# A change to a kernel

A Trainium2 kernel in raw Bass. Each change is traced through the code before it is run; then its result is given, and at the end why.

## The inputs

From the reference program:

~~~python
D_MODEL = 1024
BATCH = 1
SEQ = 256
DEPTH = 2
N_A_LAYERS = DEPTH // 2
N_B_LAYERS = DEPTH - N_A_LAYERS
RMS_EPS = 1e-6
RWKV_HEAD = 64
RWKV_HEADS = D_MODEL // RWKV_HEAD
LORA_DECAY = 64
LORA_AAA = 64
LORA_MV = 32
LORA_GATE = 160
LNX_EPS = 64e-5
ATT_HEAD = 64
HEADS_PER_GROUP = D_MODEL // ATT_HEAD
DILATED_GROUPS = ((128, 1), (512, 4), (2048, 16))
N_GROUPS = len(DILATED_GROUPS)
BLOCK = 128
ROPE_THETA = 10000.0
Q_WIDTH = N_GROUPS * HEADS_PER_GROUP * ATT_HEAD
O_WIDTH = HEADS_PER_GROUP * ATT_HEAD
D_FF = -(-8 * D_MODEL // (3 * 256)) * 256
kernel_name = "yoco_rwkv7_dilated_window_hybrid"
_drawn_inputs = setup_inputs
def setup_inputs(seed: int = 0) -> dict:
    key = jax.random.key(seed)
    ks = iter(jax.random.split(key, 64))
    D, NA, NB = D_MODEL, N_A_LAYERS, N_B_LAYERS
    nrm = lambda shape, scale: jax.random.normal(next(ks), shape, jnp.float32) * scale
    gain = lambda shape: 1.0 + nrm(shape, 0.02)
    return {
        "x": nrm((BATCH, SEQ, D), 1.0),
        "a_norm_g": gain((NA, D)),
        "a_mu": jax.random.uniform(next(ks), (NA, 6, D), jnp.float32),
        "a_w_r": nrm((NA, D, D), D ** -0.5),
        "a_w_k": nrm((NA, D, D), D ** -0.5),
        "a_w_v": nrm((NA, D, D), D ** -0.5),
        "a_w0": jax.random.uniform(next(ks), (NA, D), jnp.float32, -6.5, -1.5),
        "a_w1": nrm((NA, D, LORA_DECAY), D ** -0.5),
        "a_w2": nrm((NA, LORA_DECAY, D), 0.1 * LORA_DECAY ** -0.5),
        "a_a0": nrm((NA, D), 0.1),
        "a_a1": nrm((NA, D, LORA_AAA), D ** -0.5),
        "a_a2": nrm((NA, LORA_AAA, D), 0.5 * LORA_AAA ** -0.5),
        "a_v0": nrm((NA - 1, D), 0.1),
        "a_v1": nrm((NA - 1, D, LORA_MV), D ** -0.5),
        "a_v2": nrm((NA - 1, LORA_MV, D), 0.5 * LORA_MV ** -0.5),
        "a_g1": nrm((NA, D, LORA_GATE), D ** -0.5),
        "a_g2": nrm((NA, LORA_GATE, D), LORA_GATE ** -0.5),
        "a_k_k": 0.85 + nrm((NA, D), 0.05),
        "a_k_a": 1.0 + nrm((NA, D), 0.05),
        "a_r_k": -0.04 + nrm((NA, RWKV_HEADS, RWKV_HEAD), 0.02),
        "a_lnx_g": gain((NA, D)),
        "a_lnx_b": nrm((NA, D), 0.01),
        "a_w_o": nrm((NA, D, D), D ** -0.5),
        "kv_norm_g": gain((D,)),
        "w_kv": nrm((D, 2 * Q_WIDTH), D ** -0.5),
        "k_norm_g": gain((N_GROUPS, ATT_HEAD)),
        "b_norm_g": gain((NB, D)),
        "b_w_q": nrm((NB, D, Q_WIDTH), D ** -0.5),
        "b_q_norm_g": gain((NB, N_GROUPS, ATT_HEAD)),
        "b_w_o": nrm((NB, O_WIDTH, D), O_WIDTH ** -0.5),
        "f_norm_g": gain((DEPTH, D)),
        "f_w_gu": nrm((DEPTH, D, 2 * D_FF), D ** -0.5),
        "f_w_down": nrm((DEPTH, D_FF, D), D_FF ** -0.5),
    }
def setup_inputs(seed=0):
    import zlib
    import numpy as np
    out = dict(_drawn_inputs(seed))
    spreads = {}
    factors = {'a_w1': 8.0,
     'a_w2': 8.0,
     'a_lnx_g': 5.291,
     'a_lnx_b': 8.0,
     'kv_norm_g': 8.0,
     'k_norm_g': 8.0,
     'b_norm_g': 8.0,
     'b_q_norm_g': 8.0,
     'f_norm_g': 2.877}
    for name, (base, spread) in spreads.items():
        noise = np.random.default_rng([zlib.crc32(name.encode()), seed]).standard_normal(out[name].shape)
        drawn = base * np.exp(spread * noise) if base else spread * noise
        out[name] = __import__('jax').numpy.asarray(drawn.astype(out[name].dtype))
    for name, factor in factors.items():
        out[name] = (out[name] * factor).astype(out[name].dtype)
    return out
~~~

## The kernel

This version passes the check below. Parts that the changes do not touch are left out, as marked.

~~~python
import math
import numpy as np
import concourse.bass as bass
from concourse import mybir
from contextlib import ExitStack
F32 = mybir.dt.float32
I32 = mybir.dt.int32
F32R = mybir.dt.float32r
ALU = mybir.AluOpType
ACT = mybir.ActivationFunctionType
AX = mybir.AxisListType
P = 128
D, T = 1024, 256
KT, RT = D // P, T // P
HD = 64
LW, LG = 64, 160
FF = -(-8 * D // (3 * 256)) * 256
NF = FF // P
GROUPS = ((128, 1), (512, 4), (2048, 16))
NG = len(GROUPS)
KAPPA = math.exp(-0.5)
RMS_EPS, LNX_EPS = 1e-6, 64e-5
LEVELS = 7
NEG = -1e30
SCALE = HD ** -0.5
ROWS = ["mu0", "mu1", "mu2", "mu3", "mu4", "mu5", "w0", "a0", "k_k", "k_a", "r_k", "lnx_g", "lnx_b"]
NR = len(ROWS)
# ... lines 28 to 57 left out
CONSTS = constants()
CAT = {}
# ... lines 60 to 63 left out
NCONST = _at
def program(nc, ins, out):
    ctx = ExitStack()
    with ctx:
        def sb(name, shape, dt=F32):
            return ctx.enter_context(nc.sbuf_tensor(name, shape, dt))
        def sem(name):
            return ctx.enter_context(nc.semaphore(name))
# ... lines 72 to 83 left out
        WORK = 28000
# ... lines 85 to 91 left out
        work = first.enter_context(nc.sbuf_tensor("work", [P, WORK], F32))
        def C(name):
            a, n = CAT[name]
            return cst[:, a:a + n]
        ident, halves = C("ident"), C("halves")
        class Carve:
            def __init__(self, at=0):
                self.at = at
            def take(self, size, pattern=None, **k):
                v = work[:, self.at:self.at + size]
                self.at += size
                assert self.at <= WORK, self.at
                return v.rearrange(pattern, **k) if pattern else v
        bank = [ctx.enter_context(nc.psum_tensor(f"bank{i}", [P, 512], F32)) for i in range(3)]
        wide = ctx.enter_context(nc.psum_tensor("wide", [P, 1024], F32))
        bank += [wide[:, 0:512], wide[:, 512:1024]]
        wide2 = ctx.enter_context(nc.psum_tensor("wide2", [P, 1024], F32))
        bank += [wide2[:, 0:512], wide2[:, 512:1024]]
        bank += [ctx.enter_context(nc.psum_tensor("bank7", [P, 512], F32))]
        bank = [b[:, :] for b in bank]
        names = {}
        def S(name):
            if name not in names:
                names[name] = sem(name)
            return names[name]
# ... lines 117 to 119 left out
        M = work[:, 0:8 * 512].rearrange("p (u m t) -> p u m t", u=8, m=4)
# ... lines 121 to 130 left out
        cg = Carve(gat)
        Us = cg.take(8 * P, "p (u t) -> p u t", u=8)
        Uc = cg.take(8 * HD, "p (u t) -> p u t", u=8)
        Tc = cg.take(8 * HD, "p (u t) -> p u t", u=8)
        over_X = cg.take(8 * P)
        Xc = over_X[:, 0:8 * HD].rearrange("p (u t) -> p u t", u=8)
        ar = cg.take(8 * P, "p (n c m t) -> p n c m t", n=2, c=2, m=2)
        sz = cg.take(512, "p (n t) -> p n t", n=2)
        sa = cg.take(512, "p (n t) -> p n t", n=2)
        Gs = cg.take(4 * 129, "p (q t) -> p q t", q=4)
        Gc = cg.take(4 * 129, "p (q t) -> p q t", q=4)
        E1 = cg.take(4 * 129, "p (q t) -> p q t", q=4)
        En = sz.rearrange("p n t -> p (n t)")
        kkr = over_X[:, 0:512].rearrange("p (n t) -> p n t", n=2)
        sq = cg.take(512, "p (n t) -> p n t", n=2)
        nrm = cg.take(512)
        rn = over_X[:, 512:1024]
        kn = cg.take(512)
        t1 = cg.take(512, "p (n t) -> p n t", n=2)
        kT_ = cg.take(512, "p (n t) -> p n t", n=2)
        rkr = cg.take(512, "p (n t) -> p n t", n=2)
        bb = sq.rearrange("p n t -> p (n t)")
        kP = cg.take(512, "p (n t) -> p n t", n=2)
        bP = cg.take(512, "p (n t) -> p n t", n=2)
        vT = cg.take(512)
        gT = cg.take(512)
        bv = nrm
        Vn = cg.take(512, "p (c n i) -> p c n i", c=2, n=2)
        kPn = cg.take(256, "p (n i) -> p n i", n=2)
        bPn = cg.take(256, "p (n i) -> p n i", n=2)
        Zs = cg.take(256)
        UUs = cg.take(512, "p (c n i) -> p c n i", c=2, n=2)
        St = cg.take(256, "p (n i) -> p n i", n=2)
        oc = kkr.rearrange("p n t -> p (n t)")
        osq = kn
        on = cg.take(512, "p (c n i) -> p c n i", c=2, n=2)
        yT = cg.take(512, "p (n t) -> p n t", n=2)
        scratch0 = work[:, WORK - D:WORK]
        levels = C("levels").rearrange("p (l t) -> p l t", l=LEVELS - 1)
        BLK = (slice(0, HD), slice(HD, P))
        NGRP = D // 256
        WO_BANKS = (0, 1, 2, 7)
        EARLY = 3
        first.close()
        second = ExitStack()
        def sb2(name, shape, dt=F32):
            return second.enter_context(nc.sbuf_tensor(name, shape, dt))
        wsp = sb2("wsp", [P, 2, 2, 3072], F32R)
        hsp = sb2("hsp", [P, 2, KT * T], F32R)
        asp = sb2("asp", [P, 2, 2, T], F32R)
        fhn = sb2("fhn", [P, RT, D])
        sg = sb2("sg", [P, 2, T])
        am = sb2("am", [P, T])
        squared = sb2("squared", [P, D])
        PASSES = ((0, 0), (0, 1), (1, 0))
        gus = [wsp[:, b, :, 0:2048].rearrange("p s (k m n) -> p s k m n", k=KT, m=2) for b in range(2)]
        dns = [wsp[:, b, :, 2048:3072] for b in range(2)]
        raw = [ring[:, b * 3072:(b + 1) * 3072] for b in range(2)]
        hparts = hsp[:, :, :].rearrange("p s (k t) -> p s k t", k=KT)
        second.close()
        def sbv(name, shape):
            h = sb(name, shape)
            return h[tuple(slice(0, n) for n in shape)]
        hkq = ctx.enter_context(nc.sbuf_tensor("hkq", [P, 2, 2, KT * T], F32R))
        kparts, qparts = (hkq[:, w, :, :].rearrange("p s (k t) -> p s k t", k=KT) for w in range(2))
        rot = sbv("rot", [P, 2, 2, RT, NG, HD])
        qkg = sbv("qkg", [P, 2, NG, HD])
        asq = sbv("asq", [P, 384])
        akn, am1, am2 = (sbv(n, [P, NG, 2, HD]) for n in ("akn", "am1", "am2"))
        used = 2 * 2 * KT * T + 8 * RT // 2 * NG * HD + 2 * NG * HD + 384 + 3 * NG * 2 * HD
        sb("to_hsp", [P, 2 * 2 * 3072 - used])
        oT = sbv("oT", [P, KT, T])
        once = sbv("once", [P, 4608])
        ahn, ahn2 = (once[:, w * RT * D:(w + 1) * RT * D].rearrange("p (r d) -> p r d", r=RT) for w in range(2))
        akr = once[:, 0:1536].rearrange("p (j n) -> p j n", j=4)
        pr1, pT1 = (once[:, 1536 * (i + 1):1536 * (i + 2)].rearrange("p (h n) -> p h n", h=2) for i in range(2))
        pr0 = rows[:, 0:768].rearrange("p (h n) -> p h n", h=2)
        turned_qk = sbv("turned_qk", [P, 2 * NG * T])
        kTt, qTt = (turned_qk[:, w * NG * T:(w + 1) * NG * T].rearrange("p (g t) -> p g t", g=NG) for w in range(2))
        Vs = sbv("Vs", [P, RT, 384])
        HALF = KT // 2 * NG * P
        UNITS, RAWS = 6, 3
        wpj = ctx.enter_context(nc.sbuf_tensor("wpj", [P, 2, 2, HALF], F32R))
        pT0 = sbv("pT0", [P, 2, 384])
        pr, pT = (pr0, pr1), (pT0, pT1)
        SCORES = ((bank[2][:, 0:384], bank[7][:, 0:384]), (wide[:, 0:768], wide2[:, 0:768]))
        OUT = (bank[2][:, 384:512], bank[7][:, 384:512])
        QK = ((bank[7], bank[2]), (bank[3], bank[5]))
        rawh = [ring[:, i * HALF:(i + 1) * HALF] for i in range(RAWS)]
        asm = gsm
        MS, MV, RS = ([asm[:, a:a + 6] for a in at] for at in ((16, 40), (24, 52), (32, 58)))
        wo_v = wmix[:, :, :].rearrange("p a (b n) -> p (a b) n", n=D)
        s_ident, s_const, s_rows, s_lora = S("ident_loaded"), S("const_loaded"), S("rows_loaded"), S("lora_loaded")
        s_x = [S(f"x{r}_loaded") for r in range(RT)]
        s_gain = [S("gain0_loaded"), S("gain1_loaded")]
        s_wm = [S(f"wmix{i}_loaded") for i in range(4)]
        s_l2 = S("lora2_loaded")
        s_gu = [S(f"gate_up{i}_loaded") for i in range(2)]
        s_dn = [S(f"down{i}_loaded") for i in range(2)]
        s_raw = [S(f"projection_weights{i}_loaded") for i in range(RAWS)]
        s_wo, s_qkg, s_out = S("wo_loaded"), S("qk_gains_loaded"), S("stored")
        block = ctx.enter_context(nc.Block())
        @block.sync
        def _(sp):
            for r in range(RT):
                sp.dma_start(x[:, r, :], ins["x"][0][r * P:(r + 1) * P, :]).then_inc(s_x[r], 16)
            def load_gain(i, src):
                sp.dma_start(gain[:, i, :], src.partition_broadcast(P)).then_inc(s_gain[i], 16)
            sp.dma_start(ident, ins["const"][:, 0:P]).then_inc(s_ident, 16)
            load_gain(0, ins["a_norm_g"][0])
            sp.dma_start(rows[0:NR, :], ins["rows"]).then_inc(s_rows, 16)
            for dst, n in ((w1s, "a_w1"), (a1s, "a_a1"), (g1s, "a_g1")):
                sp.dma_start(dst, ins[n][0].rearrange("(k p) n -> p k n", p=P)).then_inc(s_lora, 16)
            cols = [ins[n][0].rearrange("(k p) n -> p k n", p=P) for n in ("a_w_r", "a_w_k", "a_w_v")]
            wo_rows = ins["a_w_o"][0].rearrange("(g n p) d -> g p n d", p=P, n=2)
            def load_mix(it):
                for i, free in ((1, "pe_k"), (0, "pe_r"), (2, "pe_v")):
                    if it is not None:
                        sp.wait_ge(S(free), it)
                    c0 = 0 if it is None else it * 256
                    sp.dma_start(wmix[:, i, :].rearrange("p (k n) -> p k n", k=KT),
                                 cols[i][:, :, bass.ds(c0, 256)]).then_inc(s_wm[i], 16)
                    if it is None and i == 1:
                        sp.dma_start(cst[:, P:NCONST], ins["const"][:, P:NCONST]).then_inc(s_const, 16)
                if it is not None:
                    sp.wait_ge(S("pe_z"), it * 2)
                    sp.wait_ge(S("pe_g"), it)
                c0 = 0 if it is None else it * 256
                sp.dma_start(w2s[:, :], ins["a_w2"][0][:, bass.ds(c0, 256)]).then_inc(s_l2, 16)
                sp.dma_start(a2s[:, :], ins["a_a2"][0][:, bass.ds(c0, 256)]).then_inc(s_l2, 16)
                sp.dma_start(g2s[:, 0, :], ins["a_g2"][0][0:P, bass.ds(c0, 256)]).then_inc(s_l2, 16)
                sp.dma_start(g2s[0:LG - P, 1, :], ins["a_g2"][0][P:LG, bass.ds(c0, 256)]).then_inc(s_l2, 16)
                if it is not None:
                    sp.wait_ge(S("pe_wo"), it * 4)
                sp.dma_start(wmix[:, 3, :].rearrange("p (n d) -> p n d", n=2),
                             wo_rows[0 if it is None else it]).then_inc(s_wm[3], 16)
            load_mix(None)
            load_gain(1, ins["f_norm_g"][0])
            for it in range(1, NGRP):
                load_mix(it)
            def load_ffn(layer, f, b, n, first):
                gu = ins["f_w_gu"][layer].rearrange("(k p) (m n) -> p m k n", p=P, m=2)
                if not first:
                    sp.wait_ge(S("dve_gu_lo"), n)
                for m in range(2):
                    sp.dma_start(raw[b][:, 0:2048].rearrange("p (k m n) -> p k m n", k=KT, m=2)[:, :, m, :],
                                 gu[:, m, :, bass.ds(f * P, P)]).then_inc(s_gu[b], 16)
                if not first:
                    sp.wait_ge(S("dve_dn_lo"), n)
                sp.dma_start(raw[b][:, 2048:3072], ins["f_w_down"][layer][bass.ds(f * P, P), :]).then_inc(s_dn[b], 16)
            def ffn(layer):
                base = layer * NF
                for b in range(2):
                    load_ffn(layer, b, b, None, True)
                with sp.Fori(1, NF // 2) as i:
                    for b in range(2):
                        done = i * 2 + (base + b - 1)
                        load_ffn(layer, i * 2 + b, b, done, False)
            ffn(0)
            sp.wait_ge(S("dve_hn"), 2 * RT)
            load_gain(0, ins["kv_norm_g"])
            load_gain(1, ins["b_norm_g"][0])
            kvw = ins["w_kv"].rearrange("(k p) (m g n) -> p m k g n", p=P, m=2, g=NG)
            qw = ins["b_w_q"][0].rearrange("(k p) (g n) -> p k g n", p=P, g=NG)
            srcs = [kvw[:, 0], qw, kvw[:, 1]]
            def load_half(p, u, fresh):
                if not fresh:
                    sp.wait_ge(S("dve_w_lo"), p * UNITS + (u + 1 - RAWS))
                c0 = p * P
                k0 = u % 2 * (KT // 2)
                for g in range(NG):
                    sp.dma_start(rawh[u % RAWS].rearrange("p (k g n) -> p k g n", g=NG, n=P)[:, :, g, :],
                                 srcs[u // 2][:, k0:k0 + KT // 2, g, bass.ds(c0, P)]).then_inc(s_raw[u % RAWS], 16)
            sp.wait_ge(S("dve_gu_lo"), NF)
            sp.wait_ge(S("dve_dn_lo"), NF)
# ... lines 306 to 326 left out
        def _(pe):
            def mm(o, a, b, start=True, stop=True):
                return pe.matmul(o, a, b, start=start, stop=stop)
            def turn_rows(src, n0):
                for r in range(RT):
                    pe.wait_ge(S(src[1]), n0 + r + 1)
                    for j in range(2):
                        for q in range(4):
                            k = 4 * j + q
                            m = pe.transpose(bank[2 * r + j][:, q * P:(q + 1) * P], src[0][:, r, k * P:(k + 1) * P], ident)
                        m.then_inc(S("pe_turned"), 1)
# ... lines 338 to 362 left out
            def project(b, i, src, name, quarters=range(4)):
                for n, k0 in ((v // 2, v % 2 * (KT // 2)) for v in quarters):
                    for k in range(k0, k0 + KT // 2):
                        w = wmix[:, i, :].rearrange("p (k n) -> p k n", k=KT)[:, k, n * P:(n + 1) * P]
                        m = mm(bank[b][:, n * T:(n + 1) * T], w, src[:, k, :], k == 0, k == KT - 1)
                if 3 in quarters:
                    m.then_inc(S(name), 1)
            def turn_output(it, chunks=range(2), b=2):
                pe.wait_ge(S("dve_on"), it * 2 + (chunks[-1] - 1))
                for n in range(2):
                    for c in chunks:
                        m = pe.transpose(bank[b][:, (2 * n + c) * P:(2 * n + c + 1) * P], on[:, c, n, :], ident)
                m.then_inc(S("pe_on"), 1)
            def product_o(it, tiles=range(RT), done=0):
                pe.wait_ge(S("dve_y"), it + done)
                if tiles[0] == 0:
                    pe.wait_ge(s_wm[3], it * 16)
                for r in tiles:
                    for j in range(2):
                        for n in range(2):
                            w = wmix[:, 3, :].rearrange("p (n d) -> p n d", n=2)[:, n, j * 512:(j + 1) * 512]
                            m = mm(bank[WO_BANKS[2 * r + j]], yT[:, n, r * P:(r + 1) * P], w, n == 0, n == 1)
                        m.then_inc(S("pe_wo"), 1)
            def group(it, behind=True, ahead=True):
                def next_keys(v):
                    if ahead:
                        if v == 0:
                            pe.wait_ge(s_wm[1], it * 16 + 32)
                        project(7, 1, xk, "pe_k", [v])
# ... lines 392 to 487 left out
                def hcols(v, u):
                    return v[:, u * HD:(u + 1) * HD]
# ... lines 490 to 528 left out
                m.then_inc(S("pe_o"), 1)
            pe.wait_ge(s_wm[1], 16)
            pe.wait_ge(S("dve_mix"), 1)
            project(7, 1, xk, "pe_k")
            pe.wait_ge(S("act_lora"), 4)
            pe.wait_ge(S("dve_mix"), 3)
            pe.wait_ge(s_const, 16)
            group(0, behind=False)
            for it in range(1, NGRP):
                group(it, ahead=it < NGRP - 1)
            turn_output(NGRP, [0])
            product_o(NGRP, [0])
            turn_output(NGRP, [1], 3)
            product_o(NGRP, [1], 1)
            def ffn(layer):
                base = layer * NF
                turn_rows((fhn, "dve_hn"), RT * (1 + layer))
                pe.wait_ge(S("dve_hsp"), 4 * (layer + 1))
                def gate_up(f, b, b_free=True):
                    pe.wait_ge(S("dve_gu_lo"), f + (base + 1))
                    if b_free:
                        pe.wait_ge(S("dve_act"), f + (base - 1))
                    for m_ in range(2):
                        o = bank[4 + b][:, m_ * T:(m_ + 1) * T]
                        for k in range(KT):
                            for n, (sw, sh) in enumerate(PASSES):
                                m = mm(o, gus[b][:, sw, k, m_, :], hparts[:, sh, k, :],
                                       k == 0 and n == 0, k == KT - 1 and n == 2)
                    m.then_inc(S("pe_gu"), 1)
                def down(f, b, first=False, last=False):
                    pe.wait_ge(S("dve_act"), f + (base + 1))
                    pe.wait_ge(S("dve_dn_lo"), f + (base + 1))
                    for r in range(RT):
                        for j in range(2):
                            for n, (sa_, sw) in enumerate(PASSES):
                                m = mm(bank[2 * r + j], asp[:, b, sa_, r * P:(r + 1) * P],
                                       dns[b][:, sw, j * 512:(j + 1) * 512], first and n == 0, last and n == 2)
                            if last:
                                m.then_inc(S("pe_sums"), 1)
                    if not last:
                        m.then_inc(S("pe_dn"), 1)
                gate_up(0, 0, False)
                gate_up(1, 1, False)
                down(0, 0, first=True)
                gate_up(2, 0)
                down(1, 1)
                with pe.Fori(1, NF // 2 - 1) as i:
                    gate_up(2 * i + 1, 1)
                    down(2 * i, 0)
                    gate_up(2 * i + 2, 0)
                    down(2 * i + 1, 1)
                f = NF - 2
                gate_up(f + 1, 1)
                down(f, 0)
                down(f + 1, 1, last=True)
            ffn(0)
            pe.wait_ge(S("dve_ffn"), 4)
            turn_rows((ahn, "dve_ahn"), 0)
            for r in range(RT):
                pe.wait_ge(S("dve_ahn"), RT + r + 1)
                for j in range(2):
                    for q in range(4):
                        k = 4 * j + q
                        m = pe.transpose(bank[4 + 2 * r + j][:, q * P:(q + 1) * P], ahn2[:, r, k * P:(k + 1) * P], ident)
                    m.then_inc(S("pe_turned"), 1)
            pe.wait_ge(S("dve_aturned"), 4)
            def heads(p, b):
                def project_half(u, tiles=range(RT)):
                    what, h = u // 2, u % 2
                    pe.wait_ge(S("dve_w_lo"), p * UNITS + (u + 1))
                    if u == 2 and b is None:
                        pe.wait_ge(S("dve_aturned"), 8)
                    src = qparts if what == 1 else kparts
                    for r in tiles:
                        if h == 0:
                            if what > 0:
                                pe.wait_ge(S("act_raw"), p * 4 + (2 * what - 1 + r))
                            elif b is not None:
                                pe.wait_ge(S("act_Vs"), b * 2 + (r + 1))
                        for k in range(KT // 2):
                            for n, (sh, sw) in enumerate(PASSES):
                                m = mm(bank[r][:, 0:384], src[:, sh, h * (KT // 2) + k, r * P:(r + 1) * P],
                                       wpj[:, h, sw, k * 384:(k + 1) * 384], h == 0 and k == 0 and n == 0,
                                       h == 1 and k == KT // 2 - 1 and n == 2)
                        m.then_inc(S("pe_half"), 1)
                def turn_qk(w, r):
                    pe.wait_ge(S("dve_kr"), p * 4 + (2 * w + r + 1))
                    if b is not None and w == 0 and r == 1:
                        pe.wait_ge(S("act_oT"), b * 2 + 1)
                    for g in range(NG):
                        m = pe.transpose(QK[w][r][:, g * P:(g + 1) * P], akr[:, 2 * w + r, g * P:(g + 1) * P], ident)
                    m.then_inc(S("pe_qkT"), 1)
                def scores(r):
                    if r == 0:
                        pe.wait_ge(S("act_qkT"), b * 4 + 4)
                        if b > 0:
                            pe.wait_ge(S("act_oT"), b * 2)
                    n = (r + 1) * P
                    for g in range(NG):
                        for h in range(2):
                            hp = slice(h * HD, (h + 1) * HD)
                            m = mm(SCORES[r][h][:, g * n:(g + 1) * n], qTt[hp, g, r * P:(r + 1) * P], kTt[hp, g, 0:n])
                            if g == NG - 1:
                                m.then_inc(S("pe_s"), 1)
                def turn_p(r):
                    for h in range(2):
                        pe.wait_ge(S("dve_pn"), b * 4 + (2 * r + h + 1))
                        for j in range(NG * (r + 1)):
                            m = pe.transpose(SCORES[r][h][:, j * P:(j + 1) * P], pr[r][:, h, j * P:(j + 1) * P], ident)
                        m.then_inc(S("pe_pT"), 1)
                def weigh(r):
                    pe.wait_ge(S("act_pT"), b * 4 + (2 * r + 2))
                    if r == 1 and p is not None:
                        pe.wait_ge(S("act_qkT"), p * 4 + 1)
                    n = NG * (r + 1)
                    for j in range(n):
                        g, s = j // (r + 1), j % (r + 1)
                        for h in range(2):
                            m = mm(OUT[r][h * HD:(h + 1) * HD, :], Vs[:, s, g * P + h * HD:g * P + (h + 1) * HD],
                                   pT[r][:, h, j * P:(j + 1) * P], j == 0, j == n - 1)
                    m.then_inc(S("pe_o2"), 1)
                A, B = p is not None, b is not None
                if A: project_half(0)
                if B: scores(0)
                if A: project_half(1)
                if B: scores(1)
                if A: project_half(2)
                if B: turn_p(0)
                if A: project_half(3)
                if B: weigh(0); turn_p(1)
                if A: turn_qk(0, 0); turn_qk(0, 1); project_half(4)
                if B: weigh(1)
                if A: project_half(5)
                if A: turn_qk(1, 0); turn_qk(1, 1)
            heads(0, None)
            for p in range(1, KT):
                heads(p, p - 1)
            heads(None, KT - 1)
            pe.wait_ge(s_wo, 16)
            pe.wait_ge(S("act_oT"), 2 * KT)
            for r in range(RT):
                for j in range(2):
                    for k in range(KT):
                        m = mm(bank[2 * r + j], oT[:, k, r * P:(r + 1) * P], wo_v[:, k, j * 512:(j + 1) * 512], k == 0, k == KT - 1)
                    m.then_inc(S("pe_awo"), 1)
            ffn(1)
        @block.scalar
        def _(act):
            def A(o, i, f, **k):
                return act.activation(o, i, f, **k)
            def squares(n, scratch, rows_ready=None, count=0):
                for r in range(RT):
                    if n == 0:
                        act.wait_ge(s_x[r], 16)
                    if rows_ready:
                        act.wait_ge(S(rows_ready), count + 2 * (r + 1))
                    if n or r:
                        act.wait_ge(S("act_ss"), n * RT + r)
                    A(scratch, x[:, r, :], ACT.Square, accum_out=small[:, r:r + 1]).then_inc(S("act_ss"), 1)
            squares(0, scratch0)
            def turned(dst, b0, n0, done):
                for r in range(RT):
                    act.wait_ge(S("pe_turned"), n0 + 2 * r + 2)
                    A(dst[:, 4:8, r * P:(r + 1) * P], bank[b0 + 2 * r + 1].rearrange("p (q t) -> p q t", q=4), ACT.Copy).then_inc(S(done), 1)
            turned(hT, 0, 0, "act_turned")
            act.wait_ge(S("pe_lora"), 1)
            A(tw[0:LW, :], bank[0][0:LW, 0:T], ACT.Tanh).then_inc(S("act_lora"), 1)
            act.wait_ge(S("pe_lora"), 2)
            A(ta[0:LW, :], bank[1][0:LW, 0:T], ACT.Copy).then_inc(S("act_lora"), 1)
            act.wait_ge(S("pe_lora"), 3)
            A(tg[:, 0, :], bank[2][:, 0:T], ACT.Sigmoid).then_inc(S("act_lora"), 1)
            A(tg[0:LG - P, 1, :], bank[3][0:LG - P, 0:T], ACT.Sigmoid).then_inc(S("act_lora"), 1)
            def pgc(n, name):
                i = ROWS.index(name)
                return pg[:, n, i:i + 1]
            def square_output(it, c):
                act.wait_ge(S("dve_oc"), it * 2 + (c - 1))
                A(osq[:, c * T:(c + 1) * T], oc[:, c * T:(c + 1) * T], ACT.Square).then_inc(S("act_osq"), 1)
            def group(it, behind=True):
                if behind:
                    square_output(it, 1)
                act.wait_ge(S("dve_pg"), it + 1)
                act.wait_ge(S("pe_z"), it * 2 + 1)
                for n in range(2):
                    m = A(sz[:, n, :], bank[0][:, n * T:(n + 1) * T], ACT.Sigmoid, bias=pgc(n, "w0"))
                m.then_inc(S("act_sz"), 1)
                act.wait_ge(S("pe_z"), it * 2 + 2)
                for n in range(2):
                    m = A(sa[:, n, :], bank[1][:, n * T:(n + 1) * T], ACT.Sigmoid, bias=pgc(n, "a0"))
                m.then_inc(S("act_sa"), 1)
                act.wait_ge(S("pe_k"), it + 1)
                if behind:
                    act.wait_ge(S("dve_on"), it * 2)
                for n in range(2):
                    A(kkr[:, n, :], bank[7][:, n * T:(n + 1) * T], ACT.Copy, scale=pgc(n, "k_k"))
                    m = A(sq[:, n, :], bank[7][:, n * T:(n + 1) * T], ACT.Square, scale=pgc(n, "k_k"))
                m.then_inc(S("act_sq"), 1)
                act.wait_ge(S("dve_G"), it + 1)
                A(E1[:, :, :], Gc[:, :, :], ACT.Exp, scale=-KAPPA).then_inc(S("act_E"), 1)
                A(En.rearrange("p (q t) -> p q t", q=4), Gc[:, :, 1:129], ACT.Exp, scale=KAPPA).then_inc(S("act_E"), 1)
                A(gsm[:, 2:4], gsm[:, 0:2], ACT.Exp, scale=-KAPPA).then_inc(S("act_E"), 1)
                act.wait_ge(S("dve_ssm"), it + 1)
                A(nrm, rn, ACT.Sqrt).then_inc(S("act_nrm"), 1)
                act.wait_ge(S("pe_g"), it + 1)
                if behind:
                    act.wait_ge(S("dve_y"), it)
                A(gT, bank[5], ACT.Copy).then_inc(S("act_g"), 1)
                act.wait_ge(S("pe_tk"), it + 1)
                A(kPn.rearrange("p n i -> p (n i)"), bank[1][:, 0:256], ACT.Copy)
                A(bPn.rearrange("p n i -> p (n i)"), bank[1][:, 256:512], ACT.Copy).then_inc(S("act_kn"), 1)
                act.wait_ge(S("pe_v"), it + 1)
                A(vT, bank[6], ACT.Copy).then_inc(S("act_v"), 1)
                act.wait_ge(S("pe_tv"), it + 1)
                A(Vn.rearrange("p c n i -> p (c n i)"), bank[6], ACT.Copy).then_inc(S("act_vn"), 1)
                act.wait_ge(S("pe_z0"), it + 1)
                A(Zs, bank[6][:, 0:256], ACT.Copy).then_inc(S("act_z"), 1)
                lo, up = BLK
                for q in range(2):
                    act.wait_ge(S("pe_T"), it * 2 + q + 1)
                    A(Tc[lo, 4 * q:4 * q + 4, :], bank[4 + q][lo, 0:256].rearrange("p (u t) -> p u t", u=4), ACT.Copy).then_inc(S("act_T"), 1)
# ... lines 749 to 764 left out
                def gu_hi(f, b, n):
                    act.wait_ge(s_gu[b], n * 32)
                    A(wsp[:, b, 0, 0:2048], raw[b][:, 0:2048], ACT.Copy).then_inc(S("act_gu_hi"), 1)
                def dn_hi(f, b, n, used=True):
                    act.wait_ge(s_dn[b], n * 16)
                    if used:
                        act.wait_ge(S("pe_dn"), f + (layer * (NF - 1) - 1))
                    A(wsp[:, b, 0, 2048:3072], raw[b][:, 2048:3072], ACT.Copy).then_inc(S("act_dn_hi"), 1)
                def silu(f, b):
                    act.wait_ge(S("pe_gu"), f + (base + 1))
                    A(sg[:, b, :], bank[4 + b][:, 0:T], ACT.Silu).then_inc(S("act_sg"), 1)
                n0 = layer * (NF // 2)
                gu_hi(0, 0, n0 + 1)
                gu_hi(1, 1, n0 + 1)
                dn_hi(0, 0, n0 + 1, False)
                squares((1, 3)[layer], squared[:, :], ("dve_xadd", "dve_awo")[layer], (4 * NGRP - 4, 0)[layer])
                for r in range(RT):
                    for j in range(2):
                        act.wait_ge(S("pe_turned"), (4, 16)[layer] + 2 * r + j + 1)
                        A(hparts[:, 0, 4 * j:4 * j + 4, r * P:(r + 1) * P],
                          bank[2 * r + j].rearrange("p (q t) -> p q t", q=4), ACT.Copy).then_inc(S("act_hsp"), 1)
                def tile(f, b, n, n2, more=True, used=True):
                    silu(f, b)
                    if more:
                        gu_hi(f + 2, b, n2)
                    dn_hi(f + 1, 1 - b, n, used)
                tile(0, 0, n0 + 1, n0 + 2, used=False)
                tile(1, 1, n0 + 2, n0 + 2)
                with act.Fori(1, NF // 2 - 1) as i:
                    tile(2 * i, 0, i + (n0 + 1), i + (n0 + 2))
                    tile(2 * i + 1, 1, i + (n0 + 2), i + (n0 + 2))
                n = n0 + NF // 2
                tile(NF - 2, 0, n, None, more=False)
                silu(NF - 1, 1)
            ffn(0)
            def rows_hi(parts, b0, n0):
                for i in range(4):
                    act.wait_ge(S("pe_turned"), n0 + i + 1)
                    r, j = i // 2, i % 2
                    A(parts[:, 0, 4 * j:4 * j + 4, r * P:(r + 1) * P],
                      bank[b0 + i].rearrange("p (q t) -> p q t", q=4), ACT.Copy).then_inc(S("act_aturned"), 1)
            def half_hi(p, u, used=True):
                act.wait_ge(s_raw[u % RAWS], p * (32 * 3) + 16 * NG * (u // RAWS + 1))
                if used:
                    act.wait_ge(S("pe_half"), p * (2 * UNITS) + 2 * (u - 1))
                A(wpj[:, u % 2, 0, :], rawh[u % RAWS], ACT.Copy).then_inc(S("act_w_hi"), 1)
            half_hi(0, 0, False)
            half_hi(0, 1, False)
            squares(2, turned_qk[:, 0:D], "dve_ffn")
            rows_hi(kparts, 0, 8)
            rows_hi(qparts, 4, 12)
            def heads(p, b, follow=True):
                def copy_raw(w, r):
                    act.wait_ge(S("pe_half"), p * (2 * UNITS) + (4 * w + r + 3))
                    A(akr[:, 2 * w + r, :], bank[r][:, 0:384], ACT.Copy).then_inc(S("act_raw"), 1)
                def square(w, r):
                    act.wait_ge(S("act_raw"), p * 4 + (2 * w + r + 1))
                    if b is not None or w or r:
                        act.wait_ge(S("dve_ass"), p * 4 + (2 * w + r))
                    A(asq, akr[:, 2 * w + r, :], ACT.Square).then_inc(S("act_asq"), 1)
                def probs(r, h):
                    i = 2 * r + h
                    act.wait_ge(S("dve_nm"), b * 4 + (i + 1))
                    A(pr[r][:, h, :], pr[r][:, h, :], ACT.Exp, bias=asm[:, 4 + i:5 + i], scale=SCALE,
                      accum_out=asm[:, 8 + i:9 + i]).then_inc(S("act_p"), 1)
                def copy_p(r, h):
                    act.wait_ge(S("pe_pT"), b * 4 + (2 * r + h + 1))
                    A(pT[r][:, h, :], SCORES[r][h], ACT.Copy).then_inc(S("act_pT"), 1)
                def copy_qk(w, dst):
                    for r in range(RT):
                        act.wait_ge(S("pe_qkT"), p * 4 + (2 * w + r + 1))
                        A(dst[:, :, r * P:(r + 1) * P], QK[w][r][:, 0:384].rearrange("p (g t) -> p g t", g=3),
                          ACT.Copy).then_inc(S("act_qkT"), 1)
                def copy_v(r):
                    act.wait_ge(S("pe_half"), p * (2 * UNITS) + (r + 11))
                    A(Vs[:, r, :], bank[r][:, 0:384], ACT.Copy).then_inc(S("act_Vs"), 1)
                def copy_o(r):
                    act.wait_ge(S("pe_o2"), b * 2 + (r + 1))
                    A(oT[:, b, r * P:(r + 1) * P], OUT[r], ACT.Copy).then_inc(S("act_oT"), 1)
                X, B = p is not None, b is not None
                if X: half_hi(p, 2)
                if B: probs(0, 0); probs(0, 1)
                if X: copy_raw(0, 0); square(0, 0); copy_raw(0, 1); square(0, 1); half_hi(p, 3)
                if B: probs(1, 0); probs(1, 1)
                if X: half_hi(p, 4)
                if B: copy_p(0, 0); copy_p(0, 1)
                if X: copy_raw(1, 0); copy_raw(1, 1); square(1, 0)
                if B: copy_o(0); copy_p(1, 0); copy_p(1, 1)
                if X: half_hi(p, 5); square(1, 1); copy_qk(0, kTt)
                if X and follow: half_hi(p + 1, 0)
                if B: copy_o(1)
                if X: copy_v(0); copy_v(1); copy_qk(1, qTt)
                if X and follow: half_hi(p + 1, 1)
            heads(0, None)
            for p in range(1, KT - 1):
                heads(p, p - 1)
            heads(KT - 1, KT - 2, follow=False)
            heads(None, KT - 1)
            ffn(1)
        @block.vector
        def _(dve):
            def tt(o, a, b, op):
                return dve.tensor_tensor(o, a, b, op)
            def stt(o, a, s, b, op0, op1):
                return dve.scalar_tensor_tensor(o, a, s, b, op0, op1)
            chain = S("dve_step")
            class Seq:
                def __init__(self, base=0):
                    self.n = base
                    self.per = 0
                    self.it = None
                def start(self, it, per):
                    self.it, self.per, self.k = it, per, 0
                def mark(self, m):
                    m.then_inc(chain, 1)
                    if self.it is None:
                        self.n += 1
                    else:
                        self.k += 1
                def sync(self):
                    if self.it is None:
                        dve.wait_ge(chain, self.n)
                    else:
                        dve.wait_ge(chain, self.it * self.per + (self.n + self.k))
                def end(self, count):
                    assert self.k == self.per, (self.k, self.per)
                    self.n += count * self.per
                    self.it = None
            q = Seq()
            def step(m):
                q.mark(m)
                q.sync()
            step(dve.memset(onec[:, :], 1.0))
            dve.memset(mhalf[:, :], -0.5).then_inc(S("dve_mhalf"), 1)
            def scale_rows(o, gi, count, r, name):
                dve.wait_ge(s_gain[gi], count)
                stt(o[:, r, :], x[:, r, :], small[:, 4 + r:5 + r], gain[:, gi, :], ALU.mult, ALU.mult).then_inc(S(name), 1)
            def norm(n, o, name, gi, count):
                for r in range(RT):
                    dve.wait_ge(S("act_ss"), n * RT + r + 1)
                    dve.tensor_scalar(small[:, 2 + r:3 + r], small[:, r:r + 1], 1.0 / D, RMS_EPS, ALU.mult, ALU.add).then_inc(S("dve_ms"), 1)
                    dve.wait_ge(S("pool_rs"), n * RT + r + 1)
                    scale_rows(o, gi, count, r, name)
            def turned(dst, b0, n0, done):
                for r in range(RT):
                    dve.wait_ge(S("pe_turned"), n0 + 2 * r + 1)
                    dve.tensor_copy(dst[:, 0:4, r * P:(r + 1) * P], bank[b0 + 2 * r].rearrange("p (q t) -> p q t", q=4)).then_inc(S(done), 1)
            norm(0, hn, "dve_hn", 0, 16)
            dve.wait_ge(S("pe_par"), 1)
            step(dve.tensor_copy(par[:, :, :], bank[7][:, 0:KT * NR].rearrange("p (k n) -> p k n", k=KT)))
            ka = ROWS.index("k_a")
            step(dve.tensor_scalar(omk[:, :], par[:, :, ka], -1.0, 1.0, ALU.mult, ALU.add))
            turned(hT, 0, 0, "dve_turned")
            dve.wait_ge(S("dve_turned"), 2)
            def difference(k0):
                ks = slice(k0, k0 + KT // 2)
                dve.tensor_scalar(dT[:, ks, 0:1], hT[:, ks, 0:1], -1.0, None, ALU.mult)
                step(tt(dT[:, ks, 1:T], hT[:, ks, 0:T - 1], hT[:, ks, 1:T], ALU.subtract))
            def mix(i, dst, name, k0=0, n=KT):
                for k in range(k0, k0 + n):
                    m = stt(dst[:, k, :], dT[:, k, :], par[:, k, i:i + 1], hT[:, k, :], ALU.mult, ALU.add)
                m.then_inc(S(name), 1)
            difference(0)
            mix(1, xs[0], "dve_xs", 0, KT // 2)
            dve.wait_ge(S("act_turned"), 2)
            difference(KT // 2)
            mix(1, xs[0], "dve_xs", KT // 2, KT // 2)
            mix(4, xs[1], "dve_xs")
            mix(5, xs[2], "dve_xs")
            for i, dst in ((2, xk), (0, xr), (3, xv)):
                mix(i, dst, "dve_mix")
            dve.wait_ge(S("dve_mix"), 3)
            dve.wait_ge(S("pe_lora"), 3)
            q.mark(dve.memset(work[:, 0:8 * 512], 0.0))
            q.mark(dve.memset(Us[HD:P, :, 0:HD], 0.0))
            step(dve.memset(Gs[:, :, 0:1], 0.0))
            dve.wait_ge(s_const, 16)
            tri_f = C("tri").rearrange("p (m t) -> p m t", m=4)
            step(dve.tensor_copy(trib[:, :, :], tri_f))
            def pgc(n, name):
                i = ROWS.index(name)
                return pg[:, n, i:i + 1]
            def v4(a):
                return a.rearrange("p (q t) -> p q t", q=4)
            def flat(a):
                return a.rearrange("p n t -> p (n t)")
# ... lines 951 to 965 left out
            def gate_output(it, c=None):
                cut = slice(0, T) if c is None else slice(c * P, (c + 1) * P)
                b = 3 if c == 1 else 2
                dve.wait_ge(S("pe_on"), it + (c or 0))
                for n in range(2):
                    m = dve.tensor_scalar(yT[:, n, cut], bank[b].rearrange("p (n t) -> p n t", n=2)[:, n, cut], pl[:, n, 0:1], pl[:, n, 1:2], ALU.mult, ALU.add)
                step(m)
                y, bo, ga = yT[:, :, cut], *(v.rearrange("p (n t) -> p n t", n=2)[:, :, cut] for v in (bv, gT))
                step(tt(y, y, bo, ALU.add))
                tt(y, y, ga, ALU.mult).then_inc(S("dve_y"), 1)
            def add_output(it, quarters=range(4)):
                for i in quarters:
                    dve.wait_ge(S("pe_wo"), it * 4 + (i - 3))
                    xv_ = x[:, i // 2, (i % 2) * 512:(i % 2 + 1) * 512]
                    tt(xv_, bank[WO_BANKS[i]], xv_, ALU.add).then_inc(S("dve_xadd"), 1)
# ... lines 981 to 1028 left out
                def turn_blocks(h):
                    dve.transpose(Tc[:, 4 * h:4 * h + 4, :].rearrange("p u t -> p (u t)"),
                                  Uc[:, 4 * h:4 * h + 4, :].rearrange("p u t -> p (u t)")).then_inc(S("dve_T"), 1)
# ... lines 1032 to 1078 left out
            def low_part(dst, src, hi, done):
                tt(dst, src, hi.bitcast(F32), ALU.subtract).then_inc(S(done), 1)
            def gu_lo(f, b, base):
                dve.wait_ge(S("act_gu_hi"), f + (base + 1))
                low_part(wsp[:, b, 1, 0:2048], raw[b][:, 0:2048], wsp[:, b, 0, 0:2048], "dve_gu_lo")
            def dn_lo(f, b, base):
                dve.wait_ge(S("act_dn_hi"), f + (base + 1))
                low_part(wsp[:, b, 1, 2048:3072], raw[b][:, 2048:3072], wsp[:, b, 0, 2048:3072], "dve_dn_lo")
            def half_lo(p, u):
                dve.wait_ge(S("act_w_hi"), p * UNITS + (u + 1))
                low_part(wpj[:, u % 2, 1, :], rawh[u % RAWS], wpj[:, u % 2, 0, :], "dve_w_lo")
# ... lines 1090 to 1098 left out
                def product(f, b, later=True):
                    if later:
                        dve.wait_ge(S("dve_act"), f + base)
                    dve.wait_ge(S("act_sg"), f + (base + 1))
                    step(tt(am[:, :], sg[:, b, :], bank[4 + b][:, T:2 * T], ALU.mult))
                    step(dve.tensor_copy(asp[:, b, 0, :], am[:, :]))
                    low_part(asp[:, b, 1, :], am[:, :], asp[:, b, 0, :], "dve_act")
# ... lines 1106 to 1112 left out
                def tile(f, b, more=True, later=True):
                    product(f, b, later)
                    if more:
                        gu_lo(f + 2, b, base)
                    dn_lo(f + 1, 1 - b, base)
# ... lines 1118 to 1135 left out
            def rows_lo(parts, b0, n0):
                for i in range(4):
                    dve.wait_ge(S("act_aturned"), n0 + i + 1)
                    r, j = i // 2, i % 2
                    part = [parts[:, s_, 4 * j:4 * j + 4, r * P:(r + 1) * P] for s_ in range(2)]
                    low_part(part[1], bank[b0 + i].rearrange("p (q t) -> p q t", q=4), part[0], "dve_aturned")
# ... lines 1142 to 1156 left out
            def heads(p, b, follow=True):
                def mean_squares(w, r):
                    j = 2 * w + r
                    dve.wait_ge(S("act_asq"), p * 4 + (j + 1))
                    dve.tensor_reduce(MS[j % 2], asq.rearrange("p (g d) -> p g d", g=6), AX.X, ALU.add).then_inc(S("dve_ass"), 1)
                    dve.wait_ge(S("dve_ass"), p * 4 + (j + 1))
                    dve.tensor_scalar(MV[j % 2], MS[j % 2], 1.0 / HD, RMS_EPS, ALU.mult, ALU.add).then_inc(S("dve_av"), 1)
                def norm_rotate(w, r):
                    j = 2 * w + r
                    dve.wait_ge(S("pool_ars"), p * 4 + (j + 1))
                    rs = RS[j % 2].rearrange("p (g o) -> p g o", o=1).broadcast_to([P, 6, HD])
                    tt(akn.rearrange("p g h d -> p (g h) d"), akr[:, j, :].rearrange("p (g d) -> p g d", g=6),
                       rs, ALU.mult).then_inc(S("dve_kn"), 1)
                    dve.wait_ge(S("dve_kn"), p * 4 + (j + 1))
                    cosb = rot[:, w, 0, r, :, :].rearrange("p g (o d) -> p g o d", o=1).broadcast_to([P, NG, 2, HD])
                    q.mark(tt(am1[:, :, :, :], akn[:, :, :, :], cosb, ALU.mult))
                    for c, d in ((0, 32), (32, 0)):
                        sinb = rot[:, w, 1, r, :, c:c + 32].rearrange("p g (o d) -> p g o d", o=1).broadcast_to([P, NG, 2, 32])
                        m = tt(am2[:, :, :, c:c + 32], akn[:, :, :, d:d + 32], sinb, ALU.mult)
                    step(m)
                    tt(akr[:, j, :], am1.rearrange("p g h d -> p (g h d)"), am2.rearrange("p g h d -> p (g h d)"), ALU.add).then_inc(S("dve_kr"), 1)
                def mask_max(r, h):
                    i = 2 * r + h
                    dve.wait_ge(S("pe_s"), b * 4 + (i + 1))
                    dve.memset(asm[:, 48 + i:49 + i], 0.0)
                    dve.tensor_tensor_reduce(pr[r][:, h, :], SCORES[r][h], C(f"mask{r}"), 1.0, 3.0 * NEG, ALU.add, ALU.max,
                                             asm[:, i:i + 1]).then_inc(S("dve_sm"), 1)
                    dve.wait_ge(S("dve_sm"), b * 4 + (i + 1))
                    dve.tensor_scalar(asm[:, 4 + i:5 + i], asm[:, i:i + 1], -SCALE, None, ALU.mult).then_inc(S("dve_nm"), 1)
                def normalise(r):
                    dve.wait_ge(S("act_p"), b * 4 + (2 * r + 2))
                    dve.reciprocal(asm[:, 12 + 2 * r:14 + 2 * r], asm[:, 8 + 2 * r:10 + 2 * r]).then_inc(S("dve_rden"), 1)
                    dve.wait_ge(S("dve_rden"), b * 2 + (r + 1))
                    for h in range(2):
                        i = 2 * r + h
                        dve.tensor_scalar(pr[r][:, h, :], pr[r][:, h, :], asm[:, 12 + i:13 + i], None, ALU.mult).then_inc(S("dve_pn"), 1)
                X, B = p is not None, b is not None
                if B: mask_max(0, 0); mask_max(0, 1)
                if X: half_lo(p, 2)
                if B: normalise(0)
                if B: mask_max(1, 0); mask_max(1, 1)
                if X: mean_squares(0, 0); half_lo(p, 3)
                if X: mean_squares(0, 1)
                if B: normalise(1)
                if X: half_lo(p, 4)
                if X: norm_rotate(0, 0); norm_rotate(0, 1); half_lo(p, 5)
                if X: mean_squares(1, 0); mean_squares(1, 1); norm_rotate(1, 0); norm_rotate(1, 1)
                if X and follow: half_lo(p + 1, 0); half_lo(p + 1, 1)
            heads(0, None)
            for p in range(1, KT - 1):
# ... lines 1207 to 1218 left out
            def root(dst, src, n):
                return pool.tensor_tensor(dst, src, mhalf[:, 0:n], ALU.pow)
            def norm_root(n):
                for r in range(RT):
                    pool.wait_ge(S("dve_ms"), n * RT + r + 1)
                    root(small[:, 4 + r:5 + r], small[:, 2 + r:3 + r], 1).then_inc(S("pool_rs"), 1)
# ... lines 1225 to 1236 left out
ROW_INPUTS = ["a_mu", "a_w0", "a_a0", "a_k_k", "a_k_a", "a_r_k", "a_lnx_g", "a_lnx_b"]
INS = ["x", "a_norm_g", "a_w_r", "a_w_k", "a_w_v", "a_w1", "a_w2", "a_a1", "a_a2", "a_g1", "a_g2", "a_w_o", "kv_norm_g", "w_kv", "k_norm_g",
       "b_norm_g", "b_w_q", "b_q_norm_g", "b_w_o", "f_norm_g", "f_w_gu", "f_w_down"]
def kernel(**inputs):
# ... lines 1241 to 1246 left out
    for name in INS + ["const", "rows"]:
        a = {"const": table, "rows": rows}.get(name)
        if a is None:
            a = np.ascontiguousarray(inputs[name])
        arrays[f"in_{name}"] = a
        args[name] = nc.dram_tensor(f"in_{name}", a.shape, mybir.dt.from_np(a.dtype), kind="ExternalInput").ap()
    out = nc.dram_tensor("out", (1, T, D), F32, kind="ExternalOutput").ap()
# ... lines 1254 to 1257 left out
~~~

## The check

Each version is built for the chip and then run in the instruction-level simulator with its race detector on. The run must end, and the outputs must be finite and agree with the reference within bounds. A version can fail by a data race, a semaphore race, a deadlock, NaN or inf, wrong values, a read of memory that it has not written, or a refusal by the build. The simulator fills memory that was never written with NaN and refuses most reads of bytes that still belong to an earlier tile.

## Change 1, to the kernel above

~~~diff
--- before.py
+++ after.py
@@ -215,7 +215,7 @@
         pr, pT = (pr0, pr1), (pT0, pT1)
         SCORES = ((bank[2][:, 0:384], bank[7][:, 0:384]), (wide[:, 0:768], wide2[:, 0:768]))
         OUT = (bank[2][:, 384:512], bank[7][:, 384:512])
-        QK = ((bank[7], bank[2]), (bank[3], bank[5]))
+        QK = ((bank[2], bank[7]), (bank[3], bank[5]))
         rawh = [ring[:, i * HALF:(i + 1) * HALF] for i in range(RAWS)]
         asm = gsm
         MS, MV, RS = ([asm[:, a:a + 6] for a in at] for at in ((16, 40), (24, 52), (32, 58)))
@@ -613,8 +613,8 @@
                         m.then_inc(S("pe_half"), 1)
                 def turn_qk(w, r):
                     pe.wait_ge(S("dve_kr"), p * 4 + (2 * w + r + 1))
-                    if b is not None and w == 0 and r == 1:
-                        pe.wait_ge(S("act_oT"), b * 2 + 1)
+                    if b is not None and w == 0:
+                        pe.wait_ge(S("act_oT"), b * 2 + r + 1)
                     for g in range(NG):
                         m = pe.transpose(QK[w][r][:, g * P:(g + 1) * P], akr[:, 2 * w + r, g * P:(g + 1) * P], ident)
                     m.then_inc(S("pe_qkT"), 1)
@@ -638,8 +638,6 @@
                         m.then_inc(S("pe_pT"), 1)
                 def weigh(r):
                     pe.wait_ge(S("act_pT"), b * 4 + (2 * r + 2))
-                    if r == 1 and p is not None:
-                        pe.wait_ge(S("act_qkT"), p * 4 + 1)
                     n = NG * (r + 1)
                     for j in range(n):
                         g, s = j // (r + 1), j % (r + 1)
@@ -656,9 +654,9 @@
                 if B: turn_p(0)
                 if A: project_half(3)
                 if B: weigh(0); turn_p(1)
-                if A: turn_qk(0, 0); turn_qk(0, 1); project_half(4)
+                if A: project_half(4)
                 if B: weigh(1)
-                if A: project_half(5)
+                if A: project_half(5, [0]); turn_qk(0, 0); turn_qk(0, 1); project_half(5, [1])
                 if A: turn_qk(1, 0); turn_qk(1, 1)
             heads(0, None)
             for p in range(1, KT):
@@ -850,10 +848,10 @@
                 if B: copy_p(0, 0); copy_p(0, 1)
                 if X: copy_raw(1, 0); copy_raw(1, 1); square(1, 0)
                 if B: copy_o(0); copy_p(1, 0); copy_p(1, 1)
-                if X: half_hi(p, 5); square(1, 1); copy_qk(0, kTt)
+                if X: half_hi(p, 5); square(1, 1)
                 if X and follow: half_hi(p + 1, 0)
                 if B: copy_o(1)
-                if X: copy_v(0); copy_v(1); copy_qk(1, qTt)
+                if X: copy_v(0); copy_qk(0, kTt); copy_v(1); copy_qk(1, qTt)
                 if X and follow: half_hi(p + 1, 1)
             heads(0, None)
             for p in range(1, KT - 1):
~~~

### Trace

**Step 1. Hunks in order.**
- `QK`: the first pair becomes `(bank[2], bank[7])`, so k row tile 0 is turned in bank 2 and tile 1 in bank 7. `QK[1]` is unchanged.
- `turn_qk`: for w == 0 with b set, both tiles now wait on `act_oT`, at 2b+1 and 2b+2.
- `weigh`: the wait on `act_qkT` at 4p+1 before r == 1 goes.
- PE order: `project_half(4)`, `weigh(1)`, `project_half(5, [0])`, both `turn_qk(0, ·)`, `project_half(5, [1])`, both `turn_qk(1, ·)`.
- ACT order: `copy_qk(0, kTt)` moves from after `square(1, 1)` to between `copy_v(0)` and `copy_v(1)`.

**Step 2. Does each tile's new bank stay free of older readers?** Bank 2 holds `SCORES[0][0]` in columns 0:384 and `OUT[0]` in 384:512. Bank 7 holds `SCORES[0][1]` and `OUT[1]`.

Take p=1, b=0. `scores(0)` fills both banks and DVE `mask_max(0, h)` reads them. `turn_p(0)` overwrites them after `dve_pn`, and `copy_p(0, h)` reads them, giving `act_pT` 1 and 2. `weigh(0)` waits for `act_pT` >= 2, then writes bank 2's upper columns. `copy_o(0)` reads those and brings `act_oT` to 1. `turn_qk(0, 0)` waits for 2·0+0+1 = 1 before it writes bank 2.

For bank 7, `weigh(1)` writes, `copy_o(1)` reads and makes `act_oT` 2, and `turn_qk(0, 1)` waits for 2. At p=4, b=3 the thresholds are 7 and 8, and at p=7, b=6 they are 13 and 14. Each equals the count after the matching `copy_o`. The Trainium skill's PSUM page demands ordering by bank and quadrant rather than by address, and these waits cover the whole bank.

**Step 3. Was the deleted wait guarding something that remains?** `pe.wait_ge(S("act_qkT"), p * 4 + 1)` kept `weigh(1)` in bank 7 behind ACT's read of k tile 0, then turned into bank 7. Now no `turn_qk` of this p precedes `weigh(1)`. ACT's last reads of bank 7 before `weigh(1)` are `copy_p(0, 1)`, covered by `act_pT` >= 4b+4, and the previous round's `copy_qk(0)`, r=1. The latter is covered by `scores(0)`, which waits for `act_qkT` >= 4b+4 on the same PE queue. At p=1 that is 4, all four copies of round 0. The deletion leaves no open pair.

**Step 4. First trip, b None.** `turn_qk` has no `act_oT` wait here. Bank 2 was last filled by the turn of `ahn`. PE passes `pe.wait_ge(S("dve_aturned"), 4)`, and `rows_lo` increments after waiting on `act_aturned`, so both readers have finished. Bank 7 was filled from `ahn2`; `u == 2 and b is None` waits for `dve_aturned` 8, before either `turn_qk`. Both banks are clear.

**Step 5. Does the split of half 5 keep the counts?** `pe_half` rises once per tile: u=4 ends at 12p+10, tile 0 of u=5 makes 12p+11, tile 1 makes 12p+12. `copy_v(r)` waits for 12p+r+11, so 11 and 12. `half_hi(p+1, 1)` waits for 12(p+1)+0 = 12p+12, after both tiles have read `wpj` slot 1. `half_hi(p+1, 0)` waits for 12p+10 and writes slot 0, which half 5 does not read. The call with `[1]` repeats the `dve_w_lo` wait at 6p+6, already met. With h=1 no start flag is used, and bank 1's accumulation stays open during turns into banks 2 and 7. A start clears bits only in its own bank, so bank 1's sums survive.

**Step 6. Can the new orders form a cycle?** Round p=1, b=0:
- PE reaches half 4: it needs `act_raw` 7 and 8 and `half_lo(1, 4)`, both upstream of any turn.
- `weigh(1)` needs `act_pT` 4, from `copy_p(1, ·)`, which need only `turn_p(1)`, earlier on PE.
- Half 5 tile 0 needs `half_lo(1, 5)`. DVE first runs `norm_rotate(0, ·)`, whose squares come early on ACT, then waits for `half_hi(1, 5)`, which asks for `pe_half` 12+8 = 20, ended by half 3.
- `turn_qk(0, 0)` needs `dve_kr` 5 and `act_oT` 1. `turn_qk(0, 1)` needs `act_oT` 2, so ACT must reach `copy_o(1)`. Before it stand `square(1, 1)`, waiting for `dve_ass` 7, and `half_hi(2, 0)`, waiting for `pe_half` 22 and its load. `dve_ass` 7 comes from `mean_squares(1, 0)`, fed by `square(1, 0)`. The load waits for `dve_w_lo` 6·2+(0+1-3) = 10, given by `half_lo(1, 3)`. Neither needs a turn.
- `copy_v(0)` needs `pe_half` 23, issued before the turns. `copy_qk(0, kTt)` needs `pe_qkT` 5 and 6, issued before tile 1. `copy_v(1)` needs 24; `copy_qk(1, qTt)` needs `pe_qkT` 7 and 8, which need `dve_kr` 7 and 8. `norm_rotate(1, ·)` stands before `half_lo(2, 0)` on DVE, so it does not depend on the late ACT work.

The Pool body that feeds `pool_ars` is left out; its visible inputs and consumers are untouched. Had `copy_qk(0)` stayed ahead of `copy_o(1)`, it would have waited on a turn that waits on `copy_o(1)`; its new place avoids that. Round 0 and the last projecting round follow the same chain, with B parts or `follow` parts dropped.

**Step 7. SBUF hazards from lateness.** `akr` tiles 0 and 1 are now read by PE later. Their next writer is `copy_raw(0, r)` of the next round, behind `pe_half` 12(p+1)+3+r. Those matmuls are issued after the turns, and the TensorE page says matmuls complete in program order. ACT has also already waited on `pe_qkT`. DVE's `norm_rotate(1, ·)` touches tiles 2 and 3 only, and the new overlap there is on distinct columns.

`kTt` is written after `scores(1)` of b, since `pe_qkT` 4p+1 comes after it on PE. Its next reader waits for `act_qkT` 4b+4, reached only after all four copies. `Vs` tile 0 is rewritten by `copy_v(0)` after `copy_o(1)`, whose `pe_o2` wait at 2b+2 follows `weigh(1)`'s last read.

**Step 8. The next round's writes.** `project_half(0)` writes bank 0 behind `act_Vs` 2b+1 and bank 1 behind 2b+2. `scores(0)` rewrites banks 2 and 7 behind `act_qkT` 4b+4 and, where b > 0, `act_oT` 2b. While ACT reads bank 2 or 7 for k, PE is in bank 1, then banks 3 and 5. Those two last held `SCORES[1]`, released by `act_pT` 4b+4. `heads(None, 7)` has no turns; the final product waits for `act_oT` 16, long after the last `copy_qk`.

**Step 9. Values and legality.** Writer and reader both index `QK[w][r]`, so the swap stays consistent. Each bank has 512 columns and 384 are used. `copy_qk` still sends r to columns `r * P` of `kTt`. No new operand kind appears.

**Step 10. Weighing.** No printed line yields a race, cycle or wrong value. The riskiest new access is the turn of k tile 0 into bank 2 beside `OUT[0]`, closed by `pe.wait_ge(S("act_oT"), b * 2 + r + 1)`. The next is the mutual wait around `copy_o(1)`, closed by moving `copy_qk(0, kTt)` behind it. The forecast is a pass.

Verdict before the run: it passes the check (chance of passing: 95 in 100).

### Result

The version passed the check. It also gave the right result on a Trainium2 chip.

## Why change 1 passed

A near version failed with a data race:

~~~text
RaceCondition: Single-core race (core 0)
WRITE(Vs) without proper synchronization with prior op READ(Vs) which is PE instruction #3039, but this WRITE is only synchronized with PE instructions through #3026.
Prior Instruction I-2764 :  PE Matmult wait:S[act_qkT]>=5 out=[dt.float32@bank7_set+384:[[512, 64], [1, 128]]] in=[dt.float32@once_set+3072:[[4608, 128], [1, 128]], dt.float32@Vs_set:[[768, 128], [1, 64]]] start_tensor_calc=True stop_tensor_calc=False tile_size=(128, 64) tile_position=(0, 0) 
[cut]
~~~

From that version to this one:

~~~diff
--- before.py
+++ after.py
@@ -216,5 +216,5 @@
         SCORES = ((bank[2][:, 0:384], bank[7][:, 0:384]), (wide[:, 0:768], wide2[:, 0:768]))
         OUT = (bank[2][:, 384:512], bank[7][:, 384:512])
-        QK = ((bank[7], bank[2]), (bank[3], bank[5]))
+        QK = ((bank[2], bank[7]), (bank[3], bank[5]))
         rawh = [ring[:, i * HALF:(i + 1) * HALF] for i in range(RAWS)]
         asm = gsm
@@ -614,6 +614,6 @@
                 def turn_qk(w, r):
                     pe.wait_ge(S("dve_kr"), p * 4 + (2 * w + r + 1))
-                    if b is not None and w == 0 and r == 1:
-                        pe.wait_ge(S("act_oT"), b * 2 + 1)
+                    if b is not None and w == 0:
+                        pe.wait_ge(S("act_oT"), b * 2 + r + 1)
                     for g in range(NG):
                         m = pe.transpose(QK[w][r][:, g * P:(g + 1) * P], akr[:, 2 * w + r, g * P:(g + 1) * P], ident)
@@ -639,6 +639,4 @@
                 def weigh(r):
                     pe.wait_ge(S("act_pT"), b * 4 + (2 * r + 2))
-                    if r == 1 and p is not None:
-                        pe.wait_ge(S("act_qkT"), p * 4 + 1)
                     n = NG * (r + 1)
                     for j in range(n):
@@ -657,6 +655,7 @@
                 if A: project_half(3)
                 if B: weigh(0); turn_p(1)
-                if A: project_half(4); turn_qk(0, 0); turn_qk(0, 1); project_half(5)
+                if A: project_half(4)
                 if B: weigh(1)
+                if A: project_half(5, [0]); turn_qk(0, 0); turn_qk(0, 1); project_half(5, [1])
                 if A: turn_qk(1, 0); turn_qk(1, 1)
             heads(0, None)
@@ -850,9 +849,8 @@
                 if X: copy_raw(1, 0); copy_raw(1, 1); square(1, 0)
                 if B: copy_o(0); copy_p(1, 0); copy_p(1, 1)
-                if X: half_hi(p, 5); square(1, 1); copy_qk(0, kTt)
+                if X: half_hi(p, 5); square(1, 1)
                 if X and follow: half_hi(p + 1, 0)
-                if X: copy_v(0); copy_v(1)
                 if B: copy_o(1)
-                if X: copy_qk(1, qTt)
+                if X: copy_v(0); copy_qk(0, kTt); copy_v(1); copy_qk(1, qTt)
                 if X and follow: half_hi(p + 1, 1)
             heads(0, None)
~~~

The delayed turns could most easily break on the reuse of `Vs`. `weigh(1)` reads both `Vs` tiles, and `copy_v` overwrites them for the next heads. In this version ACT runs `copy_o(1)` first. Its `act.wait_ge(S("pe_o2"), b * 2 + (r + 1))` at r = 1 is met only by the last matmul of `weigh(1)`. PE also issues `weigh(1)` before `project_half(5, [0])`, so `pe_half` 12p+11 comes after those reads.

The near version had neither order. PE ran `project_half(5)` before `weigh(1)`, and ACT ran `copy_v(0); copy_v(1)` before `copy_o(1)`. The `pe_half` waits in `copy_v` could be met while `weigh(1)` was pending. The message names a bank7 matmul reading `Vs` with `wait:S[act_qkT]>=5`. That is the first matmul of `weigh(1)` at p = 1, since 1·4+1 = 5. It does not print the write, which is likely `copy_v(0)` by its place.

The moved turns stay safe through `act_oT` at 2b+r+1. ACT reaches `copy_o(1)` before it waits for any turn in `copy_qk(0, kTt)`, so no cycle forms. The deciding rule, from the message, is that a write must be ordered after earlier reads of the same bytes. The orders come from the code.

The trace in hindsight. The forecast was right. Step 7 decided it: `Vs` is rewritten after `copy_o(1)`, whose `pe_o2` wait at 2b+2 follows the last read in `weigh(1)`. Step 6 closed the cycle and its counts recompute correctly: 20, 22, 10, 23 and 24.

Step 8 is false where it says "While ACT reads bank 2 or 7 for k, PE is in bank 1, then banks 3 and 5". At p = 1, `pe_qkT` 5 lets ACT read bank 2 while PE turns tile 1 into bank 7. PE may also start the next round in bank 0 after `act_Vs`. Neither touches the bank being read.

Step 6 left the Pool body open; the run completed, which settles that doubt.

To carry over. When projections and weighted sums are reordered across two engines, check that the copy overwriting the values waits on the last matmul that reads them, or on a later matmul's increment, and not on one issued before it.
